# A change to a kernel

A Trainium2 kernel in Tile for eight cores. Each change is traced through the code before it is run; then its result is given, and at the end why.

## The inputs

From the reference program:

~~~python
D_MODEL = 1024
BATCH = 1
SEQ = 512
DEPTH = 2
HEAD_DIM = 64
GRID_W = 64
NEG_INF = -1e30
MLA_HEADS = 4
MLA_NOPE = 64
MLA_ROPE = 32
MLA_V = 64
Q_LORA = 256
KV_LORA = 128
ROPE_THETA = 10000.0
Q_BLOCK = 128
SWA_HEADS = 4
SWA_KV_HEADS = 2
SWA_HALF = 128
NA_HEADS = 4
NA_KH_MAX = 8
NA_KW = 16
DIL_CONFIGS = ((128, 1), (512, 4), (2048, 16))
DIL_GROUPS = 3
DIL_HEADS = 4
T5_BUCKETS = 32
T5_MAX_DIST = 1024
T5_HEADS = SWA_HEADS + DIL_GROUPS * DIL_HEADS
N_BRANCH = 4
BRANCH_W = 256
D_FF = 4 * D_MODEL
PLE_DIM = 256
SPLIT_WIDTHS = (Q_LORA, KV_LORA, MLA_ROPE,
                SWA_HEADS * HEAD_DIM, SWA_KV_HEADS * HEAD_DIM, SWA_KV_HEADS * HEAD_DIM,
                3 * NA_HEADS * HEAD_DIM, 3 * DIL_GROUPS * DIL_HEADS * HEAD_DIM,
                N_BRANCH * D_MODEL)
IN_COLS = sum(SPLIT_WIDTHS)
kernel_name = 'hybrid_gated_parallel_encoder'
_drawn_inputs = setup_float32
def setup_float32(seed: int = 0) -> dict:
    key = jax.random.key(0)
    ks = jax.random.split(key, 22)
    beta = (8 * DEPTH) ** -0.25
    def nrm(k, shape, scale):
        return jax.random.normal(k, shape, jnp.float32) * scale
    L = DEPTH
    return {
        'x': nrm(ks[0], (BATCH, SEQ, D_MODEL), 1.0),
        'p': nrm(ks[1], (DEPTH, BATCH, SEQ, PLE_DIM), 1.0),
        'ln_emb_g': 1.0 + nrm(ks[2], (D_MODEL,), 0.02),
        'ln_emb_b': nrm(ks[3], (D_MODEL,), 0.02),
        'rel_bias': nrm(ks[4], (T5_BUCKETS, T5_HEADS), 0.2),
        'w_in': nrm(ks[5], (L, D_MODEL, IN_COLS), D_MODEL ** -0.5),
        'mla_q_norm': 1.0 + nrm(ks[6], (L, Q_LORA), 0.02),
        'mla_w_uq': nrm(ks[7], (L, Q_LORA, MLA_HEADS * (MLA_NOPE + MLA_ROPE)), Q_LORA ** -0.5),
        'mla_kv_norm': 1.0 + nrm(ks[8], (L, KV_LORA), 0.02),
        'mla_w_ukv': nrm(ks[9], (L, KV_LORA, MLA_HEADS * (MLA_NOPE + MLA_V)), KV_LORA ** -0.5),
        'swa_sink': nrm(ks[10], (L, SWA_HEADS), 1.0),
        'na_rpb': nrm(ks[11], (L, NA_HEADS, 2 * NA_KH_MAX - 1, 2 * NA_KW - 1), 0.2),
        'w_branch': nrm(ks[12], (L, N_BRANCH, BRANCH_W, D_MODEL), BRANCH_W ** -0.5),
        'w_out': nrm(ks[13], (L, D_MODEL, D_MODEL), beta * D_MODEL ** -0.5),
        'ln1_g': 1.0 + nrm(ks[14], (L, D_MODEL), 0.02),
        'ln1_b': nrm(ks[15], (L, D_MODEL), 0.02),
        'w_ff1': nrm(ks[16], (L, D_MODEL, D_FF), beta * D_MODEL ** -0.5),
        'w_ff2': nrm(ks[17], (L, D_FF, D_MODEL), beta * D_FF ** -0.5),
        'w_ple': nrm(ks[18], (L, PLE_DIM, D_MODEL), beta * PLE_DIM ** -0.5),
        'w_ple_gate': nrm(ks[19], (L, D_MODEL, D_MODEL), D_MODEL ** -0.5),
        'ln2_g': 1.0 + nrm(ks[20], (L, D_MODEL), 0.02),
        'ln2_b': nrm(ks[21], (L, D_MODEL), 0.02),
    }
def setup_float32(seed=0):
    import zlib
    import numpy as np
    out = dict(_drawn_inputs(seed))
    spreads = {}
    factors = {'ln_emb_g': 2.865,
     'ln_emb_b': 2.749,
     'rel_bias': 8.0,
     'mla_q_norm': 8.0,
     'mla_kv_norm': 8.0,
     'swa_sink': 64.0,
     'na_rpb': 7.831}
    for name, (base, spread) in spreads.items():
        noise = np.random.default_rng([zlib.crc32(name.encode()), seed]).standard_normal(out[name].shape)
        drawn = base * np.exp(spread * noise) if base else spread * noise
        out[name] = jnp.asarray(drawn.astype(out[name].dtype))
    for name, factor in factors.items():
        out[name] = (out[name] * factor).astype(out[name].dtype)
    return out
def setup_inputs():
    return {k: jnp.asarray(v).astype(jnp.bfloat16) for k, v in setup_float32(0).items()}
~~~

## The kernel

This version passes the check below. Parts that the changes do not touch are left out, as marked.

~~~python
import numpy as np
from concourse import bass, mybir
BF = mybir.dt.bfloat16
F32 = mybir.dt.float32
F16 = mybir.dt.float16
ALU = mybir.AluOpType
ACT = mybir.ActivationFunctionType
AX = mybir.AxisListType
G8 = [list(range(8))]
C8 = ("core_a", "core_b", "hbm")
ALPHA = 4.0 ** 0.25
NEG = -1e30
def input_shard_spec():
    return {
        "x": (None, C8, None),
        "w_branch": (None, None, None, C8),
        "w_ff1": (None, None, C8),
        "w_ff2": (None, C8, None),
        "w_ple": (None, None, C8),
        "w_ple_gate": (None, None, C8),
    }
def _bf16(a):
    import ml_dtypes
    return np.ascontiguousarray(a).astype(ml_dtypes.bfloat16)
def _bucket(rel):
    n = np.abs(rel)
    big = 8 + (np.log(np.maximum(n, 1).astype(np.float32) / np.float32(8)) / np.float32(np.log(128.0)) * np.float32(8)).astype(np.int32)
    big = np.minimum(big, 15)
    return np.where(rel > 0, 16, 0) + np.where(n < 8, n, big)
def _tables():
    x = np.arange(1024)
    d = x - 511
    bk = _bucket(d)
    oh = np.zeros((2, 33, 3, 1024), np.float32)
    always = np.ones(1024, bool)
    ok = {
        (0, 0): None,
        (0, 1): np.abs(d) <= 128,
        (0, 2): None,
        (1, 0): (d % 4 == 0) & (np.abs(d) <= 256),
        (1, 1): np.abs(d) <= 64,
        (1, 2): (d % 16 == 0) & (np.abs(d) <= 1024),
    }
    for (p, s), m in ok.items():
        if m is None:
            oh[p, 32, s, :] = 0.0 if s == 0 else NEG
            continue
        oh[p, 32, s, ~m] = NEG
        for b in range(32):
            oh[p, b, s, m & (bk == b) & always] = 1.0
    c = np.arange(64)
    st = np.clip(c - 8, 0, 48)
    okc = (c[None, :] >= st[:, None]) & (c[None, :] < st[:, None] + 16)
    nm = np.where(okc, 0.0, NEG)
    na = np.zeros((2, 128, 512), np.float32)
    na[0] = np.tile(nm, (2, 8))
    fl = np.zeros((8, 128, 8), np.float32)
    for r in range(8):
        a = 1.0 - (r % 2)
        b = 1.0 - a
        fl[r, :, 0] = a
        fl[r, :, 1] = b
        fl[r, :, 2] = b * 0.125
        fl[r, :, 3] = a * (96.0 ** -0.5)
        fl[r, :, 4] = NEG * a
        fl[r, :, 5] = NEG * b
    inv = (np.float32(10000.0) ** (-np.arange(16, dtype=np.float32) / np.float32(16))).astype(np.float32)
    ang = np.arange(512, dtype=np.float32)[None, :] * inv[:, None]
    co, si = np.cos(ang), np.sin(ang)
    cs = np.concatenate([co, co, -si, si], 0)
    eye = np.eye(128)
    mk = np.zeros((128, 4, 128), np.float32)
    eu = np.zeros((128, 3, 128), np.float32)
    for part in range(2):
        for i in range(4):
            for u in range(3):
                mk[part * 12 + i * 3 + u, i, :] = -1.0
                eu[part * 12 + i * 3 + u, u, :] = 1.0
    cst = np.concatenate([eye, eye[::-1], mk.reshape(128, 512), eu.reshape(128, 384)], 1)
    return oh, na, fl, cs, cst
def kernel(tc, ins, outs):
    nc = tc.nc
    out = outs[0]
    oh_np, na_np, fl_np, cs_np, eye_np = _tables()
    oh_d = nc.inline_tensor(_bf16(oh_np.reshape(2, 33, 3072)), name="tbl_oh")
    na_d = nc.inline_tensor(_bf16(na_np), name="tbl_na")
    fl_d = nc.inline_tensor(fl_np, name="tbl_fl")
    cs_d = nc.inline_tensor(np.ascontiguousarray(cs_np.astype(np.float32)), name="tbl_cs")
    eye_d = nc.inline_tensor(_bf16(eye_np), name="tbl_eye")
    tq_d = nc.dram_tensor("toep", [8, 1024], BF)
    pid = nc.sync.partition_id()
    par = nc.sync.snap(pid % 2)
    hh = nc.sync.snap(pid // 2)
    h64 = nc.sync.snap(hh * 64)
    hp64 = nc.sync.snap((hh // 2) * 64)
    def B(v, lo, hi):
        return v.with_bounds(min_val=lo, max_val=hi)
    def sel(a, b):
        return nc.sync.snap(B(a + par * B(b - a, -8000, 8000), 0, 7900))
    offs = {}
# ... lines 101 to 110 left out
    with contextlib.ExitStack() as es:
        cp = es.enter_context(tc.sbuf_pool(name="const", bufs=1))
        wp = es.enter_context(tc.sbuf_pool(name="wts", bufs=1))
        ap = es.enter_context(tc.sbuf_pool(name="acts", bufs=1))
        tp = es.enter_context(tc.sbuf_pool(name="tmp", bufs=2))
        pp = es.enter_context(tc.psum_pool(name="ps", bufs=1))
        def psum(tag, shape=(128, 512), dt=F32):
            return pp.tile(list(shape), dt, tag=tag, name=tag, bufs={"m": 2, "s": 3, "o": 2, "g": 1}[tag])
        dma = nc.sync.dma_start
        adma = nc.scalar.dma_start
        V, S, T = nc.vector, nc.scalar, nc.tensor
        SYNC = mybir.DependencyInfo(mybir.DependencyClass.Sync, mybir.DependencyReason.DATA)
        def ldma(out, in_, after=None):
            d = nc.sync.dma_start(out=out, in_=in_)
            if after is not None:
                tc.add_manual_dep(d.ins, after.ins.name, SYNC, reason="hold the load back")
            return d
        def allgather(dst, src, pattern="R p f -> S p R f"):
            with tc.collective(replica_groups=G8, shared_outs=[dst], sems=1) as cc:
                (recv,) = cc.sems
                inc = cc.remote_dma_broadcast_einops(dst, src, remote_sem=recv, repeat=pattern)
                cc.wait_inc(recv, inc, acquire=[dst])
        def alltoall(dst, src, pattern="R p S f -> S p R f"):
            with tc.collective(replica_groups=G8, shared_outs=[dst], sems=1) as cc:
                (recv,) = cc.sems
                inc = cc.remote_dma_broadcast_einops(dst, src, remote_sem=recv, rearrange=pattern)
                cc.wait_inc(recv, inc, acquire=[dst])
        xt = ap.tile([64, 1024], BF, name="xt", tag="bigD")
        dma(xt[:], ins["x"][0, :, :])
        cst_b = cp.tile([128, 1152], BF, name="cst_b")
        adma(cst_b[:, 0:256], eye_d[:, 0:256])
        I, J = cst_b[:, 0:128], cst_b[:, 128:256]
        mmask = cst_b[:, 256:768]
        EU = [cst_b[:, 768 + 128 * u : 896 + 128 * u] for u in range(3)]
        lnrE = cp.tile([16, 128], BF, name="lnrE")
        for j, nm in enumerate(("ln_emb_g", "ln_emb_b")):
            adma(lnrE[8 * j : 8 * j + 8, :], ins[nm][:].rearrange("(a b) -> a b", b=128))
        scr = cp.tile([128, 8], F32, name="scr")
        nc.gpsimd.memset(scr[:], 1.0)
        def warm(func, after=None):
            S.activation(scr[0:1, 0:1], scr[0:1, 1:2] if after is None else after, func, scale=0.0)
        warm(ACT.Sqrt)
        fl = cp.tile([128, 8], F32, name="fl")
        adma(fl[:], fl_d[bass.ds(nc.scalar.partition_id(), 1), :, :].rearrange("o p f -> (o p) f"))
        fA, fB, fB8, fS, penA, penB = (fl[:, i : i + 1] for i in range(6))
        adma(cst_b[:, 256:1152], eye_d[:, 256:1152])
        lnr = cp.tile([64, 128], BF, name="lnr")
        for j, nm in enumerate(("ln1_g", "ln1_b", "ln2_g", "ln2_b")):
            adma(lnr[16 * j : 16 * j + 16, :], ins[nm][:, :].rearrange("l (a b) -> (l a) b", b=128))
        ones = cp.tile([128, 128], BF, name="ones")
        nc.gpsimd.memset(ones[:], 1.0)
        onem = cp.tile([128, 128], BF, name="onem")
        nc.gpsimd.memset(onem[:], 1.0 / 1024)
        W = []
        for l in range(2):
# ... lines 166 to 169 left out
            ):
                w[nm] = wp.tile(shp, BF, name=f"w{nm}{l}")
            W.append(w)
        def wcols(l, off, n):
            return ins["w_in"][l, :, bass.ds(off, n)].rearrange("(k p) c -> p k c", p=128)
        def load_x(l, after=None):
            w = W[l]
            w["x"] = wp.tile([128, 8, 448], BF, name=f"wx{l}", tag="wx")
            ldma(w["x"][:, :, 0:416], ins["w_in"][l, :, 0:416].rearrange("(k p) c -> p k c", p=128), after)
            nc.gpsimd.tensor_copy(w["x"][:, :, 416:432], w["x"][:, :, 400:416])
            nc.gpsimd.tensor_copy(w["x"][:, :, 432:448], w["x"][:, :, 384:400])
        def load_proj(l, after=None):
            w = W[l]
            for nm, n in (("qk0", 128), ("q", 128), ("k", 128), ("v", 192)):
                w[nm] = wp.tile([128, 8, n], BF, name=f"w{nm}{l}", tag=f"w{nm}")
            for nm, parts in (("q", ("q1", "q2")), ("k", ("k1", "k2")), ("qk0", ("q0", "k0")), ("v", ("v0", "v1", "v2"))):
                for j, o in enumerate(parts):
                    ldma(w[nm][:, :, j * 64 : j * 64 + 64], wcols(l, offs[o], 64), after)
        def load_mla(l, after=None):
            w = W[l]
            ldma(w["gq"][:], ins["mla_q_norm"][l, :].rearrange("(k p) -> p k", p=128), after)
            ldma(w["gkv"][:], ins["mla_kv_norm"][l, :].rearrange("(k p) -> p k", p=128), after)
            ldma(w["uq"][:, :, 0:96], ins["mla_w_uq"][l, :, bass.ds(hh * 96, 96)].rearrange("(k p) c -> p k c", p=128), after)
            nc.gpsimd.tensor_copy(w["uq"][:, :, 96:112], w["uq"][:, :, 80:96])
            nc.gpsimd.tensor_copy(w["uq"][:, :, 112:128], w["uq"][:, :, 64:80])
            ldma(w["ukv"][:], ins["mla_w_ukv"][l, :, bass.ds(hh * 128, 128)], after)
            nc.gpsimd.tensor_scalar(w["uq"][:], w["uq"][:], fA, None, op0=ALU.mult)
            nc.gpsimd.tensor_scalar(w["ukv"][:, 0:64], w["ukv"][:, 0:64], fA, None, op0=ALU.mult)
        def load_gates(l, after=None):
            W[l]["g"] = wp.tile([128, 8, 4, 128], BF, name=f"wg{l}", tag="wg")
            for n in range(4):
                ldma(W[l]["g"][:, :, n, :], wcols(l, pid * 128 + (4000 + 1024 * n), 128), after)
        def load_br(l, after=None):
            wb = ins["w_branch"]
            for n, (half, slot) in enumerate(((0, 0), (1, 0), (0, 1), (0, 2))):
                ldma(W[l]["br"][half * 64 : half * 64 + 64, slot, :, :], wb[l, n, :, :].rearrange("(h p) c -> p h c", p=64), after)
        def load_o(l, after=None):
            W[l]["o"] = wp.tile([128, 8, 1024], BF, name=f"wo{l}", tag="wo")
            for j in range(2):
                ldma(W[l]["o"][:, 4 * j : 4 * j + 4, :], ins["w_out"][l, 512 * j : 512 * j + 512, :].rearrange("(k p) c -> p k c", p=128), after)
        def load_ff(l, after1=None, after2=None):
            w = W[l]
            for nm, shp in (("f1", [128, 8, 512]), ("f2", [128, 4, 1024]), ("pg", [128, 8, 128])):
                w[nm] = wp.tile(shp, BF, name=f"w{nm}{l}", tag=f"w{nm}")
            ldma(w["f1"][:], ins["w_ff1"][l, :, :].rearrange("(k p) c -> p k c", p=128), after1)
            ldma(w["pg"][:], ins["w_ple_gate"][l, :, :].rearrange("(k p) c -> p k c", p=128), after1)
            ldma(w["f2"][:], ins["w_ff2"][l, :, :].rearrange("(k p) c -> p k c", p=128), after2 or after1)
        load_x(0)
        load_mla(0)
        cstb = ap.tile([128, 512], F32, name="cst_raw", tag="ah", bufs=2)
        csown = cp.tile([128, 64], F32, name="csown")
        dma(csown[64:128, :], cs_d[:, bass.ds(pid * 64, 64)])
        load_proj(0)
        oht = ap.tile([33, 3072], BF, name="oht", tag="bigB")
        dma(oht[:], oh_d[bass.ds(par, 1), :, :].rearrange("o p f -> (o p) f"))
        rb = cp.tile([33, 3], BF, name="rb")
        nc.gpsimd.memset(rb[:], 1.0)
        rbi = ins["rel_bias"]
        for u in range(3):
            off = nc.sync.snap(B(hh + par * (8, 4, 12)[u], 0, 15))
            with nc.allow_non_contiguous_dma(reason="one column of a small table"):
                dma(rb[0:32, u : u + 1], rbi[:, bass.ds(off, 1)])
        dma(cstb[64:128, :], cs_d[:, :])
        nam = ap.tile([128, 512], BF, name="nam", tag="nam")
        dma(nam[:], na_d[bass.ds(par, 1), :, :].rearrange("o p f -> (o p) f"))
        sk = cp.tile([128, 2], BF, name="sk")
# ... lines 236 to 238 left out
        sink = cp.tile([128, 2, 3], F32, name="sink")
        nc.gpsimd.memset(sink[:], NEG)
        def bc(t, n, m, inner):
            a = t.unsqueeze(2) if inner else t.unsqueeze(1)
            return a.to_broadcast([128, n, m])
        lncE = cp.tile([128, 16], F32, name="lncE")
        lnc = cp.tile([128, 64], F32, name="lnc")
        hall = ap.tile([128, 8, 512], F16, name="hall")
        hall4 = hall[:].rearrange("p k (r t) -> p k r t", t=64)
        def layernorm(z, g, b, name, split=True, send=True):
            zz = tp.tile([128, 512], BF, name="zz", bufs=1)
            for q in range(2):
                S.activation(zz[:, q * 256 : q * 256 + 256], z[:, q * 256 : q * 256 + 256], ACT.Square)
            st = psum("m")
            st2 = psum("m")
            for k in range(8):
                T.matmul(st[:, 0:64], lhsT=onem[:], rhs=z[:, k * 64 : k * 64 + 64], start=(k == 0), stop=(k == 7))
            for k in range(8):
                T.matmul(st2[:, 0:64], lhsT=onem[:], rhs=zz[:, k * 64 : k * 64 + 64], start=(k == 0), stop=(k == 7))
            mean = tp.tile([128, 64], F32, name="mean")
            V.tensor_copy(mean[:], st[:, 0:64])
            msq = tp.tile([128, 64], F32, name="msq")
            V.tensor_tensor(msq[:], mean[:], mean[:], op=ALU.mult)
            var = tp.tile([128, 64], F32, name="var")
            V.tensor_tensor(var[:], st2[:, 0:64], msq[:], op=ALU.subtract)
            V.tensor_scalar(var[:], var[:], 0.0, 1e-5, op0=ALU.max, op1=ALU.add)
            S.activation(var[:], var[:], ACT.Sqrt)
            z3 = z[:].rearrange("p (k t) -> p k t", t=64)
            zc = tp.tile([128, 8, 64], F32, name="zc", bufs=1)
            V.tensor_tensor(zc[:], z3, bc(mean[:], 8, 64, False), op=ALU.subtract)
            rs = tp.tile([128, 64], F32, name="rs")
            V.reciprocal(rs[:], var[:])
            V.tensor_tensor(zc[:], zc[:], bc(rs[:], 8, 64, False), op=ALU.mult)
            h = ap.tile([128, 8, 64], F16, name=name, tag="h", bufs=2)
            for k in range(4, 8):
                S.activation(h[:, k, :], zc[:, k, :], ACT.Identity, scale=g[:, k : k + 1], bias=b[:, k : k + 1])
            t_ = tp.tile([128, 4, 64], F32, name="lnt", bufs=1)
            V.tensor_tensor(t_[:], zc[:, 0:4], bc(g[:, 0:4], 4, 64, True), op=ALU.mult)
            V.tensor_tensor(h[:, 0:4], t_[:], bc(b[:, 0:4], 4, 64, True), op=ALU.add)
            hv = h[:].rearrange("p k t -> p (k t)")
            if send:
                allgather(hall4, h[:], "R p k t -> S p k R t")
            lo = None
            if split:
                lo = tp.tile([128, 8, 64], F16, name="hlo", bufs=1)
                V.tensor_tensor(t_[:], t_[:], bc(b[:, 0:4], 4, 64, True), op=ALU.add)
                V.tensor_tensor(lo[:, 0:4], t_[:], h[:, 0:4], op=ALU.subtract)
                zt = tp.tile([128, 4, 64], F32, name="lnu", bufs=1)
                for k in range(4, 8):
                    S.activation(zt[:, k - 4, :], zc[:, k, :], ACT.Identity, scale=g[:, k : k + 1], bias=b[:, k : k + 1])
                V.tensor_tensor(lo[:, 4:8], zt[:], h[:, 4:8], op=ALU.subtract)
            return hv, lo
        xps = psum("m", [128, 512], BF)
        for k in range(8):
            T.transpose(xps[:, k * 64 : k * 64 + 64], xt[:, k * 128 : k * 128 + 128], I[0:64, 0:64])
        zx = ap.tile([128, 512], BF, name="zx", tag="z")
        V.tensor_copy(zx[:], xps[:])
        lnp = psum("g", [128, 80], BF)
# ... lines 297 to 300 left out
        T.transpose(lnp[:, 16:80], lnr[:, :], I[0:64, 0:64])
        V.tensor_copy(lnc[:], lnp[:, 16:80])
        for l in range(2):
            V.tensor_scalar(sink[:, l, 1:2], sk[:, l : l + 1], fA, penB, op0=ALU.mult, op1=ALU.add)
        I16 = cp.tile([128, 128], F16, name="I16")
        nc.gpsimd.tensor_copy(I16[:], I)
        fBI = cp.tile([128, 128], F16, name="fBI")
        V.tensor_scalar(fBI[:], I, fB, None, op0=ALU.mult)
        selq = cp.tile([128, 128], BF, name="selq")
        nc.gpsimd.memset(selq[:], 0.0)
        V.tensor_scalar(selq[0:64, 0:64], I[0:64, 0:64], fB[0:64], None, op0=ALU.mult)
        selk = cp.tile([128, 128], BF, name="selk")
        nc.gpsimd.memset(selk[:], 0.0)
        V.tensor_scalar(selk[:, 0:64], I[:, 64:128], fB, None, op0=ALU.mult)
        rt = cp.tile([128, 512], F32, name="rt")
# ... lines 316 to 319 left out
        trow = ap.tile([1, 3, 1024], BF, name="trow", tag="bigC")
        for u in range(3):
            for c in range(2):
                tps = psum("o")
                T.matmul(tps[0:1, :], lhsT=rb[:, u : u + 1], rhs=oht[:, u * 1024 + c * 512 : u * 1024 + c * 512 + 512], start=True, stop=True)
                V.tensor_copy(trow[:, u, c * 512 : c * 512 + 512], tps[0:1, :])
        dma(tq_d[0:3, :], trow[0:1, :, :])
        dma(tq_d[3:4, :], trow[0:1, 2, :])
        with nc.allow_non_contiguous_dma(reason="small relative bias table"):
# ... lines 329 to 333 left out
        hank = ap.tile([128, 4, 896], BF, name="hank", tag="bigA")
        for u in range(4):
            dma(hank[:, u, :], bass.AP(tq_d, u * 1024, [[1, 128], [1, 896]]))
        bias = []
        for u in range(4):
            bt = cp.tile([128, 4, 512], BF, name=f"bias{u}")
            for i in range(4):
                bp = psum("o")
                T.matmul(bp[:], lhsT=J, rhs=hank[:, u, 384 - 128 * i : 896 - 128 * i], start=True, stop=(u < 2))
                if u >= 2:
                    T.matmul(bp[:], lhsT=I, rhs=nam[:], start=False, stop=True)
                if i % 2:
                    S.activation(bt[:, i, :], bp[:], ACT.Copy)
                else:
                    V.tensor_copy(bt[:, i, :], bp[:])
            bias.append(bt)
        load_gates(0)
        q0h = ap.tile([128, 512], F16, name="q0h")
        q0l = ap.tile([128, 512], F16, name="q0l")
        k0h = ap.tile([128, 512], F16, name="k0h")
        k0l = ap.tile([128, 512], F16, name="k0l")
        q1p = ap.tile([128, 512], F16, name="q1p")
        q2p = ap.tile([128, 512], F16, name="q2p")
        vt = ap.tile([128, 4, 3, 65], F16, name="vt")
        xn = ap.tile([128, 4, 64], F32, name="xn")
        yn = ap.tile([128, 13, 64], F16, name="yn")
        mxb = ap.tile([128, 128], BF, name="mxb")
# ... lines 361 to 363 left out
        zer = cp.tile([128, 128], BF, name="zer")
        nc.gpsimd.memset(zer[:], 0.0)
        ms = ap.tile([128, 2, 64], F32, name="ms")
        yt1 = ap.tile([128, 512], F16, name="yt1")
        yt2 = ap.tile([64, 512], F16, name="yt2")
        kk = ap.tile([128, 512], F16, name="kk")
        mrecv = ap.tile([128, 8, 64], F16, name="mrecv")
        precv = ap.tile([128, 8, 64], F16, name="precv")
        pw = []
        def ple_tables(after):
            pt = ap.tile([128, 2, 4, 256], BF, name="pt", tag="bigD")
            ldma(pt[:], ins["p"][:, 0, :, :].rearrange("l (i q) c -> q l i c", q=128), after)
            for l in range(2):
                ldma(W[l]["ple"][:], ins["w_ple"][l, :, :].rearrange("(k p) c -> p k c", p=128), after)
            pT = ap.tile([128, 2, 2, 512], BF, name="pT", tag="bigB")
            for l in range(2):
                for k in range(2):
                    ptp = psum("g", [128, 512], BF)
                    for i in range(4):
                        T.transpose(ptp[:, i * 128 : i * 128 + 128], pt[:, l, i, k * 128 : k * 128 + 128], I)
                    V.tensor_copy(pT[:, l, k, :], ptp[:])
                pwp = psum("g")
                for k in range(2):
                    T.matmul(pwp[:], lhsT=W[l]["ple"][:, k, :], rhs=pT[:, l, k, :], start=(k == 0), stop=(k == 1))
                pwt = cp.tile([128, 512], F16, name=f"pw{l}")
                S.activation(pwt[:], pwp[:], ACT.Copy, scale=0.5)
                pw.append(pwt)
        for l in range(2):
            w = W[l]
            def hk(k):
                return hall[:, k, :]
            def htok(k, i):
                return hall[:, k, i * 128 : i * 128 + 128]
            ah = ap.tile([128, 512], F32, name=f"ah{l}", tag="ah", bufs=2)
            nc.gpsimd.tensor_scalar(ah[:], h, ALPHA, None, op0=ALU.mult)
            with tc.high_priority():
# ... lines 400 to 406 left out
                csq = tp.tile([128, 192], BF, name="csq")
# ... lines 408 to 411 left out
                rka = tp.tile([128, 64], F32, name="rka")
                rkb = tp.tile([128, 64], F32, name="rkb")
# ... lines 414 to 425 left out
                xg = tp.tile([128, 2, 4, 64], F16, name="xg", bufs=1)
                S.activation(xg[:, 0], xn[:], ACT.Copy)
                V.tensor_tensor(xg[:, 1], xn[:], xg[:, 0], op=ALU.subtract)
                xall = ap.tile([128, 8, 512], F16, name="xall", tag="bigA")
                allgather(xall[:].rearrange("p a (r t) -> p a r t", t=64), xg[:].rearrange("p e a t -> p (e a) t"), "R p a t -> S p a R t")
            qps = psum("m")
# ... lines 432 to 435 left out
            kps = psum("m")
# ... lines 437 to 439 left out
            xps = psum("m")
            for k in range(8):
                T.matmul(xps[:], lhsT=w["qk0"][:, k, :], rhs=hk(k), start=(k == 0), stop=(k == 7))
            xo = tp.tile([128, 512], F16, name="xo", bufs=1)
            S.activation(xo[:], xps[:], ACT.Copy)
            with tc.high_priority():
# ... lines 446 to 453 left out
                qf = tp.tile([128, 512], F32, name="qf", bufs=1)
# ... lines 455 to 461 left out
            if l == 0:
                load_o(0, first)
                load_br(0, first)
                load_ff(0, first)
                load_mla(1, first)
                load_br(1, first)
            bs = [bias[0], bias[1], bias[2 + l]]
            qk = [[(q0h, k0h), (q0l, k0h), (q0h, k0l)], [(q1p, kk)], [(q2p, kk)]]
            mx = tp.tile([128, 4, 3], F32, name="mx", bufs=1)
            def span(u, i):
                return (max(0, i - 1) * 128, min(4, i + 2) * 128) if u == 1 else (0, 512)
            def rowmax(u):
                qt, kt_ = qk[u][0]
                for i in range(4):
                    a, b = span(u, i)
                    s_ = psum("s")
                    T.matmul(s_[:, a:b], lhsT=qt[:, i * 128 : i * 128 + 128], rhs=kt_[:, a:b], start=True, stop=True)
                    js = tp.tile([128, 512], BF, name="js")
                    V.tensor_tensor_reduce(js[:, a:b], s_[:, a:b], bs[u][:, i, a:b], 1.0, sink[:, l, u : u + 1], ALU.add, ALU.max, mx[:, i, u : u + 1])
            rowmax(0)
            rowmax(1)
            rowmax(2)
            mb = tp.tile([128, 4], F32, name="mb")
            V.reduce_max(mb[:], mx[:], axis=AX.X)
            mt = tp.tile([128, 4, 3], F32, name="mt")
# ... lines 487 to 492 left out
            mrow = tp.tile([128, 512], BF, name="mrow", bufs=1)
            V.tensor_tensor(mrow[:], mps[:], mmask, op=ALU.mult)
            es_ = tp.tile([128, 4, 3], F32, name="es")
            V.tensor_tensor(es_[:], sink[:, l, :].unsqueeze(1).to_broadcast([128, 4, 3]), mt[:], op=ALU.subtract)
            S.activation(es_[:], es_[:], ACT.Exp)
            vown = tp.tile([128, 4, 64], F16, name="vown", bufs=1)
            for i2 in range(2):
                vps = psum("m")
                for e in range(2):
                    for k in range(8):
                        T.matmul(vps[:, e * 192 : e * 192 + 192], lhsT=htok(k, 2 * i2 + e), rhs=w["v"][:, k, :], start=(k == 0), stop=(k == 7))
                vv = vps[:, 0:384].rearrange("p (e u c) -> p e u c", e=2, u=3)
                S.activation(vown[:, 2 * i2 : 2 * i2 + 2, :], vv[:, :, 0, :], ACT.Copy, scale=fB)
                V.tensor_copy(vt[:, 2 * i2 : 2 * i2 + 2, 1:3, 0:64], vv[:, :, 1:3, :])
            vup = psum("m")
            for i in range(4):
                T.matmul(vup[:, i * 64 : i * 64 + 64], lhsT=xall[:, 2, i * 128 : i * 128 + 128], rhs=w["ukv"][:, 64:128], start=True, stop=True)
            V.scalar_tensor_tensor(vt[:, :, 0, 0:64], vup[:, 0:256].rearrange("p (i c) -> p i c", i=4), fA, vown[:], op0=ALU.mult, op1=ALU.add)
            PTa = ap.tile([128, 3, 4, 512], F16, name="PTa", tag="bigD")
# ... lines 512 to 531 left out
            den = tp.tile([128, 4, 3], F32, name="den")
            for g_ in range(2):
                V.tensor_tensor(den[:, 2 * g_ : 2 * g_ + 2, :], opv[g_][:, :, :, 64], es_[:, 2 * g_ : 2 * g_ + 2, :], op=ALU.add)
            ds = tp.tile([128, 4], F32, name="ds")
            V.reduce_sum(ds[:], den[:], axis=AX.X)
            V.tensor_scalar(ds[:], ds[:], fB, None, op0=ALU.mult)
            f3 = tp.tile([128, 4, 3], F32, name="f3")
# ... lines 539 to 543 left out
            ynf = yn[:].rearrange("p a c -> p (a c)")
# ... lines 545 to 548 left out
            y2all = ap.tile([64, 8, 512], F16, name="y2all", tag="bigC")
# ... lines 550 to 555 left out
            V.tensor_copy(yt1[:], y1p[:])
            y1all = ap.tile([128, 8, 512], F16, name="y1all", tag="bigB")
            allgather(y1all[:], yt1[:])
            if l == 0:
                load_x(1, first)
                load_proj(1, first)
            tg = []
            for n in range(4):
                gp = psum("g")
                for k in range(8):
                    T.matmul(gp[:], lhsT=w["g"][:, k, n, :], rhs=hk(k), start=(k == 0), stop=(k == 7))
                t = ap.tile([128, 512], F16, name=f"tg{n}")
                S.activation(t[:], gp[:], ACT.Tanh, scale=0.5)
                tg.append(t)
            where = {0: (y1all, 0, 0, 0), 1: (y1all, 1, 0, 0), 2: (y2all, 0, 1, 0), 3: (y1all, 0, 2, 1)}
            acc = None
            for n in (2, 1, 0, 3):
# ... lines 573 to 577 left out
                gb = tp.tile([128, 512], F16, name="gb")
# ... lines 579 to 581 left out
                else:
                    na_ = tp.tile([128, 512], F16, name="acc", bufs=3)
# ... lines 584 to 587 left out
            zp = psum("m")
# ... lines 589 to 591 left out
            z = ap.tile([128, 512], F16, name="z1", tag="z")
            V.scalar_tensor_tensor(z[:], zp[:], 0.5, ah[:], op0=ALU.mult, op1=ALU.add)
            h1, _ = layernorm(z, lnc[:, 8 * l : 8 * l + 8], lnc[:, 16 + 8 * l : 24 + 8 * l], f"h1_{l}", split=False)
            ah1 = ap.tile([128, 512], F32, name=f"ah1{l}", tag="ah", bufs=2)
            nc.gpsimd.tensor_scalar(ah1[:], h1, ALPHA, None, op0=ALU.mult)
            f = ap.tile([128, 4, 512], BF, name="ff")
            for c in range(4):
# ... lines 599 to 603 left out
                rl = tp.tile([128, 512], BF, name="rl")
                S.activation(rl[:], fp[:], ACT.Relu)
                V.tensor_tensor(f[:, c, :], rl[:], rl[:], op=ALU.mult)
            if l == 0:
                ple_tables(first)
                load_gates(1, ff_first)
                load_o(1, ff_first)
# ... lines 611 to 613 left out
            pgt = tp.tile([128, 512], F16, name="pgt", bufs=1)
            S.activation(pgt[:], pgp[:], ACT.Tanh, scale=0.5)
            warm(ACT.Sqrt, pgt[0:1, 0:1])
            ple = tp.tile([128, 8, 64], F16, name="ple", bufs=1)
            V.scalar_tensor_tensor(ple[:].rearrange("p s t -> p (s t)"), pgt[:], 1.0, pw[l][:], op0=ALU.add, op1=ALU.mult)
            alltoall(precv[:], ple[:])
            res = ap.tile([128, 512], F32, name=f"res{l}", tag="res")
            nc.gpsimd.tensor_tensor(res[:], ah1[:], precv[:].rearrange("p k t -> p (k t)"), op=ALU.add)
            z2 = ap.tile([128, 512], F16, name="z2", tag="z")
            for hf in range(2):
                fo = ap.tile([128, 8, 4, 64], F16, name=f"fo{hf}", tag=("bigA", "bigD")[hf])
# ... lines 625 to 633 left out
                frecv = ap.tile([128, 8, 256], F16, name=f"frecv{hf}", tag=("bigB", "bigC")[hf])
# ... lines 635 to 640 left out
            if l == 0:
                load_ff(1, zsm)
# ... lines 643 to 645 left out
        ot = ap.tile([64, 1024], BF, name="ot")
        V.tensor_copy(ot[:], otp[:])
        oall = ap.tile([64, 8, 1024], BF, name="oall", tag="bigD")
# ... lines 649 to 651 left out
~~~

## The check

Each version is built for the chip and then run in the instruction-level simulator with its race detector on. The run must end, and the outputs must be finite and agree with the reference within bounds. A version can fail by a data race, a semaphore race, a deadlock, NaN or inf, wrong values, a read of memory that it has not written, or a refusal by the build. The simulator fills memory that was never written with NaN and refuses most reads of bytes that still belong to an earlier tile. Tile gives a tile its slot at its first write; tiles of one tag take their slots in the order in which the code first writes them, while other ready work may be reordered; a deadlock over slots is found when the kernel is built.

## Change 1, to the kernel above

~~~diff
--- before.py
+++ after.py
@@ -31,8 +31,7 @@
     x = np.arange(1024)
     d = x - 511
     bk = _bucket(d)
-    oh = np.zeros((2, 33, 3, 1024), np.float32)
-    always = np.ones(1024, bool)
+    oh = np.zeros((2, 99, 1024), np.float32)
     ok = {
         (0, 0): None,
         (0, 1): np.abs(d) <= 128,
@@ -43,11 +42,11 @@
     }
     for (p, s), m in ok.items():
         if m is None:
-            oh[p, 32, s, :] = 0.0 if s == 0 else NEG
+            oh[p, 96 + s, :] = 0.0 if s == 0 else NEG
             continue
-        oh[p, 32, s, ~m] = NEG
+        oh[p, 96 + s, ~m] = NEG
         for b in range(32):
-            oh[p, b, s, m & (bk == b) & always] = 1.0
+            oh[p, 32 * s + b, m & (bk == b)] = 1.0
     c = np.arange(64)
     st = np.clip(c - 8, 0, 48)
     okc = (c[None, :] >= st[:, None]) & (c[None, :] < st[:, None] + 16)
@@ -82,10 +81,13 @@
     nc = tc.nc
     out = outs[0]
     oh_np, na_np, fl_np, cs_np, eye_np = _tables()
-    oh_d = nc.inline_tensor(_bf16(oh_np.reshape(2, 33, 3072)), name="tbl_oh")
+    oh_d = nc.inline_tensor(_bf16(oh_np), name="tbl_oh")
     na_d = nc.inline_tensor(_bf16(na_np), name="tbl_na")
     fl_d = nc.inline_tensor(fl_np, name="tbl_fl")
     cs_d = nc.inline_tensor(np.ascontiguousarray(cs_np.astype(np.float32)), name="tbl_cs")
+    rb_np = np.zeros((99, 3), np.float32)
+    rb_np[96:99] = np.eye(3)
+    rb_d = nc.inline_tensor(_bf16(rb_np), name="tbl_rb")
     eye_d = nc.inline_tensor(_bf16(eye_np), name="tbl_eye")
     tq_d = nc.dram_tensor("toep", [8, 1024], BF)
     pid = nc.sync.partition_id()
@@ -118,6 +120,7 @@
             return pp.tile(list(shape), dt, tag=tag, name=tag, bufs={"m": 2, "s": 3, "o": 2, "g": 1}[tag])
         dma = nc.sync.dma_start
         adma = nc.scalar.dma_start
+        es.enter_context(tc.manual_schedule(engines={mybir.EngineType.PE}))
         V, S, T = nc.vector, nc.scalar, nc.tensor
         SYNC = mybir.DependencyInfo(mybir.DependencyClass.Sync, mybir.DependencyReason.DATA)
         def ldma(out, in_, after=None):
@@ -215,20 +218,20 @@
             ldma(w["pg"][:], ins["w_ple_gate"][l, :, :].rearrange("(k p) c -> p k c", p=128), after1)
             ldma(w["f2"][:], ins["w_ff2"][l, :, :].rearrange("(k p) c -> p k c", p=128), after2 or after1)
         load_x(0)
+        oht = ap.tile([99, 1024], BF, name="oht", tag="bigB")
+        dma(oht[:], oh_d[bass.ds(par, 1), :, :].rearrange("o p f -> (o p) f"))
+        rb = cp.tile([99, 3], BF, name="rb")
+        dma(rb[:], rb_d[:, :])
+        rbi = ins["rel_bias"]
+        for u in range(3):
+            off = nc.sync.snap(B(hh + par * (8, 4, 12)[u], 0, 15))
+            with nc.allow_non_contiguous_dma(reason="one column of a small table"):
+                dma(rb[32 * u : 32 * u + 32, u : u + 1], rbi[:, bass.ds(off, 1)])
         load_mla(0)
         cstb = ap.tile([128, 512], F32, name="cst_raw", tag="ah", bufs=2)
         csown = cp.tile([128, 64], F32, name="csown")
         dma(csown[64:128, :], cs_d[:, bass.ds(pid * 64, 64)])
         load_proj(0)
-        oht = ap.tile([33, 3072], BF, name="oht", tag="bigB")
-        dma(oht[:], oh_d[bass.ds(par, 1), :, :].rearrange("o p f -> (o p) f"))
-        rb = cp.tile([33, 3], BF, name="rb")
-        nc.gpsimd.memset(rb[:], 1.0)
-        rbi = ins["rel_bias"]
-        for u in range(3):
-            off = nc.sync.snap(B(hh + par * (8, 4, 12)[u], 0, 15))
-            with nc.allow_non_contiguous_dma(reason="one column of a small table"):
-                dma(rb[0:32, u : u + 1], rbi[:, bass.ds(off, 1)])
         dma(cstb[64:128, :], cs_d[:, :])
         nam = ap.tile([128, 512], BF, name="nam", tag="nam")
         dma(nam[:], na_d[bass.ds(par, 1), :, :].rearrange("o p f -> (o p) f"))
@@ -238,6 +241,7 @@
                 dma(sk[:, l : l + 1], ins["swa_sink"][l, bass.ds(hh, 1)].unsqueeze(0).to_broadcast([128, 1]))
         sink = cp.tile([128, 2, 3], F32, name="sink")
         nc.gpsimd.memset(sink[:], NEG)
+        load_gates(0)
         def bc(t, n, m, inner):
             a = t.unsqueeze(2) if inner else t.unsqueeze(1)
             return a.to_broadcast([128, n, m])
@@ -245,6 +249,10 @@
         lnc = cp.tile([128, 64], F32, name="lnc")
         hall = ap.tile([128, 8, 512], F16, name="hall")
         hall4 = hall[:].rearrange("p k (r t) -> p k r t", t=64)
+        def spin(n, rhs=None):
+            d = psum("g")
+            for _ in range(n):
+                T.matmul(d[:], lhsT=J, rhs=mmask if rhs is None else rhs, start=True, stop=True)
         def layernorm(z, g, b, name, split=True, send=True):
             zz = tp.tile([128, 512], BF, name="zz", bufs=1)
             for q in range(2):
@@ -255,6 +263,7 @@
                 T.matmul(st[:, 0:64], lhsT=onem[:], rhs=z[:, k * 64 : k * 64 + 64], start=(k == 0), stop=(k == 7))
             for k in range(8):
                 T.matmul(st2[:, 0:64], lhsT=onem[:], rhs=zz[:, k * 64 : k * 64 + 64], start=(k == 0), stop=(k == 7))
+            spin(8)
             mean = tp.tile([128, 64], F32, name="mean")
             V.tensor_copy(mean[:], st[:, 0:64])
             msq = tp.tile([128, 64], F32, name="msq")
@@ -278,6 +287,8 @@
             hv = h[:].rearrange("p k t -> p (k t)")
             if send:
                 allgather(hall4, h[:], "R p k t -> S p k R t")
+            if not split:
+                spin(10, hv)
             lo = None
             if split:
                 lo = tp.tile([128, 8, 64], F16, name="hlo", bufs=1)
@@ -293,13 +304,14 @@
             T.transpose(xps[:, k * 64 : k * 64 + 64], xt[:, k * 128 : k * 128 + 128], I[0:64, 0:64])
         zx = ap.tile([128, 512], BF, name="zx", tag="z")
         V.tensor_copy(zx[:], xps[:])
-        lnp = psum("g", [128, 80], BF)
+        lnp = psum("s", [128, 16], BF)
         T.transpose(lnp[:, 0:16], lnrE[:, :], I[0:16, 0:16])
         V.tensor_copy(lncE[:], lnp[:, 0:16])
         with tc.high_priority():
             h, hlo = layernorm(zx, lncE[:, 0:8], lncE[:, 8:16], "hE")
-        T.transpose(lnp[:, 16:80], lnr[:, :], I[0:64, 0:64])
-        V.tensor_copy(lnc[:], lnp[:, 16:80])
+        lnp2 = psum("s", [128, 64], BF)
+        T.transpose(lnp2[:], lnr[:, :], I[0:64, 0:64])
+        V.tensor_copy(lnc[:], lnp2[:])
         for l in range(2):
             V.tensor_scalar(sink[:, l, 1:2], sk[:, l : l + 1], fA, penB, op0=ALU.mult, op1=ALU.add)
         I16 = cp.tile([128, 128], F16, name="I16")
@@ -317,37 +329,35 @@
         V.tensor_scalar(rt[0:64, :], rt[0:64, :], fB8[0:64], None, op0=ALU.mult)
         V.tensor_scalar(rt[0:64, :], rt[0:64, :], fS[0:64], None, op0=ALU.add)
         V.tensor_scalar(rt[64:128, :], cstb[64:128, :], fS[64:128], None, op0=ALU.mult)
-        trow = ap.tile([1, 3, 1024], BF, name="trow", tag="bigC")
-        for u in range(3):
-            for c in range(2):
-                tps = psum("o")
-                T.matmul(tps[0:1, :], lhsT=rb[:, u : u + 1], rhs=oht[:, u * 1024 + c * 512 : u * 1024 + c * 512 + 512], start=True, stop=True)
-                V.tensor_copy(trow[:, u, c * 512 : c * 512 + 512], tps[0:1, :])
-        dma(tq_d[0:3, :], trow[0:1, :, :])
-        dma(tq_d[3:4, :], trow[0:1, 2, :])
+        trow = ap.tile([3, 1024], BF, name="trow", tag="bigC")
+        for c in range(2):
+            tps = psum("o")
+            T.matmul(tps[0:3, :], lhsT=rb[:], rhs=oht[:, c * 512 : c * 512 + 512], start=True, stop=True)
+            V.tensor_copy(trow[:, c * 512 : c * 512 + 512], tps[0:3, :])
+        dma(tq_d[0:3, :], trow[:, :])
+        dma(tq_d[3:4, :], trow[2:3, :])
         with nc.allow_non_contiguous_dma(reason="small relative bias table"):
             for l in range(2):
                 dst = tq_d[bass.ds(par * 2 + (2 + l), 1), :].rearrange("o x -> (o x)")
                 dst = dst[48 : 48 + 960].rearrange("(a b) -> a b", b=64)[:, 0:31]
                 src = ins["na_rpb"][l, bass.ds(hh, 1), :, :].rearrange("o a b -> (o a) b")
                 dma(dst, src)
-        hank = ap.tile([128, 4, 896], BF, name="hank", tag="bigA")
-        for u in range(4):
-            dma(hank[:, u, :], bass.AP(tq_d, u * 1024, [[1, 128], [1, 896]]))
         bias = []
-        for u in range(4):
-            bt = cp.tile([128, 4, 512], BF, name=f"bias{u}")
-            for i in range(4):
-                bp = psum("o")
-                T.matmul(bp[:], lhsT=J, rhs=hank[:, u, 384 - 128 * i : 896 - 128 * i], start=True, stop=(u < 2))
-                if u >= 2:
-                    T.matmul(bp[:], lhsT=I, rhs=nam[:], start=False, stop=True)
-                if i % 2:
-                    S.activation(bt[:, i, :], bp[:], ACT.Copy)
-                else:
-                    V.tensor_copy(bt[:, i, :], bp[:])
-            bias.append(bt)
-        load_gates(0)
+        def bias_tables():
+            hank = ap.tile([128, 4, 896], BF, name="hank", tag="bigD")
+            dma(hank[:], bass.AP(tq_d, 0, [[1, 128], [1024, 4], [1, 896]]))
+            for u in (0, 1, 2, 3):
+                bt = cp.tile([128, 4, 512], BF, name=f"bias{u}")
+                for i in range(4):
+                    bp = psum("o")
+                    T.matmul(bp[:], lhsT=J, rhs=hank[:, u, 384 - 128 * i : 896 - 128 * i], start=True, stop=(u < 2))
+                    if u >= 2:
+                        T.matmul(bp[:], lhsT=I, rhs=nam[:], start=False, stop=True)
+                    if i % 2:
+                        S.activation(bt[:, i, :], bp[:], ACT.Copy)
+                    else:
+                        V.tensor_copy(bt[:, i, :], bp[:])
+                bias.append(bt)
         q0h = ap.tile([128, 512], F16, name="q0h")
         q0l = ap.tile([128, 512], F16, name="q0l")
         k0h = ap.tile([128, 512], F16, name="k0h")
@@ -371,7 +381,7 @@
         precv = ap.tile([128, 8, 64], F16, name="precv")
         pw = []
         def ple_tables(after):
-            pt = ap.tile([128, 2, 4, 256], BF, name="pt", tag="bigD")
+            pt = ap.tile([128, 2, 4, 256], BF, name="pt", tag="bigC")
             ldma(pt[:], ins["p"][:, 0, :, :].rearrange("l (i q) c -> q l i c", q=128), after)
             for l in range(2):
                 ldma(W[l]["ple"][:], ins["w_ple"][l, :, :].rearrange("(k p) c -> p k c", p=128), after)
@@ -428,16 +438,40 @@
                 V.tensor_tensor(xg[:, 1], xn[:], xg[:, 0], op=ALU.subtract)
                 xall = ap.tile([128, 8, 512], F16, name="xall", tag="bigA")
                 allgather(xall[:].rearrange("p a (r t) -> p a r t", t=64), xg[:].rearrange("p e a t -> p (e a) t"), "R p a t -> S p a R t")
-            qps = psum("m")
+            tg = []
+            def gate(n):
+                gp = psum("g")
+                for k in range(8):
+                    T.matmul(gp[:], lhsT=w["g"][:, k, n, :], rhs=hk(k), start=(k == 0), stop=(k == 7))
+                t = ap.tile([128, 512], F16, name=f"tg{n}")
+                S.activation(t[:], gp[:], ACT.Tanh, scale=0.5)
+                tg.append(t)
+            bs = [bias[0], bias[1], bias[2 + l]] if l else []
+            qk = [[(q0h, k0h), (q0l, k0h), (q0h, k0l)], [(q1p, kk)], [(q2p, kk)]]
+            mx = tp.tile([128, 4, 3], F32, name="mx", bufs=1)
+            def span(u, i):
+                return (max(0, i - 1) * 128, min(4, i + 2) * 128) if u == 1 else (0, 512)
+            def rowmax(u):
+                qt, kt_ = qk[u][0]
+                for i in range(4):
+                    a, b = span(u, i)
+                    s_ = psum("s")
+                    T.matmul(s_[:, a:b], lhsT=qt[:, i * 128 : i * 128 + 128], rhs=kt_[:, a:b], start=True, stop=True)
+                    js = tp.tile([128, 512], BF, name="js")
+                    V.tensor_tensor_reduce(js[:, a:b], s_[:, a:b], bs[u][:, i, a:b], 1.0, sink[:, l, u : u + 1], ALU.add, ALU.max, mx[:, i, u : u + 1])
+            qps = psum("s")
             for k in range(8):
                 T.matmul(qps[:], lhsT=w["q"][:, k, :], rhs=hk(k), start=(k == 0), stop=(k == 7))
             S.activation(q1p[0:64, :], qps[0:64, :], ACT.Copy, scale=0.125)
             V.tensor_scalar(q2p[64:128, :], qps[64:128, :], 0.125, None, op0=ALU.mult)
-            kps = psum("m")
+            kps = psum("s")
             for k in range(8):
                 T.matmul(kps[:], lhsT=w["k"][:, k, :], rhs=hk(k), start=(k == 0), stop=(k == 7))
             S.activation(kk[:], kps[:], ACT.Copy)
-            xps = psum("m")
+            if l == 1:
+                rowmax(1)
+                rowmax(2)
+            xps = psum("s")
             for k in range(8):
                 T.matmul(xps[:], lhsT=w["qk0"][:, k, :], rhs=hk(k), start=(k == 0), stop=(k == 7))
             xo = tp.tile([128, 512], F16, name="xo", bufs=1)
@@ -460,27 +494,34 @@
                 nc.gpsimd.tensor_copy(k0h[64:128, :], xall[64:128, 3, :])
                 nc.gpsimd.tensor_copy(k0l[64:128, :], xall[64:128, 7, :])
             if l == 0:
+                load_br(0, first)
                 load_o(0, first)
-                load_br(0, first)
                 load_ff(0, first)
-                load_mla(1, first)
-                load_br(1, first)
-            bs = [bias[0], bias[1], bias[2 + l]]
-            qk = [[(q0h, k0h), (q0l, k0h), (q0h, k0l)], [(q1p, kk)], [(q2p, kk)]]
-            mx = tp.tile([128, 4, 3], F32, name="mx", bufs=1)
-            def span(u, i):
-                return (max(0, i - 1) * 128, min(4, i + 2) * 128) if u == 1 else (0, 512)
-            def rowmax(u):
-                qt, kt_ = qk[u][0]
-                for i in range(4):
-                    a, b = span(u, i)
-                    s_ = psum("s")
-                    T.matmul(s_[:, a:b], lhsT=qt[:, i * 128 : i * 128 + 128], rhs=kt_[:, a:b], start=True, stop=True)
-                    js = tp.tile([128, 512], BF, name="js")
-                    V.tensor_tensor_reduce(js[:, a:b], s_[:, a:b], bs[u][:, i, a:b], 1.0, sink[:, l, u : u + 1], ALU.add, ALU.max, mx[:, i, u : u + 1])
+            else:
+                load_o(1, first)
+                load_ff(1, first)
+            vown = tp.tile([128, 4, 64], F16, name="vown", bufs=1)
+            for i2 in range(2):
+                vps = psum("m")
+                for e in range(2):
+                    for k in range(8):
+                        T.matmul(vps[:, e * 192 : e * 192 + 192], lhsT=htok(k, 2 * i2 + e), rhs=w["v"][:, k, :], start=(k == 0), stop=(k == 7))
+                vv = vps[:, 0:384].rearrange("p (e u c) -> p e u c", e=2, u=3)
+                S.activation(vown[:, 2 * i2 : 2 * i2 + 2, :], vv[:, :, 0, :], ACT.Copy, scale=fB)
+                V.tensor_copy(vt[:, 2 * i2 : 2 * i2 + 2, 1:3, 0:64], vv[:, :, 1:3, :])
+            vup = psum("m")
+            for i in range(4):
+                T.matmul(vup[:, i * 64 : i * 64 + 64], lhsT=xall[:, 2, i * 128 : i * 128 + 128], rhs=w["ukv"][:, 64:128], start=True, stop=True)
+            V.scalar_tensor_tensor(vt[:, :, 0, 0:64], vup[:, 0:256].rearrange("p (i c) -> p i c", i=4), fA, vown[:], op0=ALU.mult, op1=ALU.add)
+            if l == 0:
+                ple_tables(None)
+                bias_tables()
+                bs[:] = [bias[0], bias[1], bias[2]]
+                rowmax(1)
+                rowmax(2)
             rowmax(0)
-            rowmax(1)
-            rowmax(2)
+            gate(0)
+            gate(1)
             mb = tp.tile([128, 4], F32, name="mb")
             V.reduce_max(mb[:], mx[:], axis=AX.X)
             mt = tp.tile([128, 4, 3], F32, name="mt")
@@ -495,19 +536,6 @@
             es_ = tp.tile([128, 4, 3], F32, name="es")
             V.tensor_tensor(es_[:], sink[:, l, :].unsqueeze(1).to_broadcast([128, 4, 3]), mt[:], op=ALU.subtract)
             S.activation(es_[:], es_[:], ACT.Exp)
-            vown = tp.tile([128, 4, 64], F16, name="vown", bufs=1)
-            for i2 in range(2):
-                vps = psum("m")
-                for e in range(2):
-                    for k in range(8):
-                        T.matmul(vps[:, e * 192 : e * 192 + 192], lhsT=htok(k, 2 * i2 + e), rhs=w["v"][:, k, :], start=(k == 0), stop=(k == 7))
-                vv = vps[:, 0:384].rearrange("p (e u c) -> p e u c", e=2, u=3)
-                S.activation(vown[:, 2 * i2 : 2 * i2 + 2, :], vv[:, :, 0, :], ACT.Copy, scale=fB)
-                V.tensor_copy(vt[:, 2 * i2 : 2 * i2 + 2, 1:3, 0:64], vv[:, :, 1:3, :])
-            vup = psum("m")
-            for i in range(4):
-                T.matmul(vup[:, i * 64 : i * 64 + 64], lhsT=xall[:, 2, i * 128 : i * 128 + 128], rhs=w["ukv"][:, 64:128], start=True, stop=True)
-            V.scalar_tensor_tensor(vt[:, :, 0, 0:64], vup[:, 0:256].rearrange("p (i c) -> p i c", i=4), fA, vown[:], op0=ALU.mult, op1=ALU.add)
             PTa = ap.tile([128, 3, 4, 512], F16, name="PTa", tag="bigD")
             ops = [psum("o"), psum("o")]
             for o in ops:
@@ -541,6 +569,7 @@
             ynv = yn[:, 0:12, :].rearrange("p (i u) c -> p i u c", u=3)
             for g_ in range(2):
                 V.tensor_tensor(ynv[:, 2 * g_ : 2 * g_ + 2], opv[g_][:, :, :, 0:64], f3[:, 2 * g_ : 2 * g_ + 2, :].unsqueeze(3).to_broadcast([128, 2, 3, 64]), op=ALU.mult)
+            gate(2)
             ynf = yn[:].rearrange("p a c -> p (a c)")
             y2p = psum("s")
             for i in range(4):
@@ -553,20 +582,11 @@
                 T.matmul(y1p[:, i * 128 : i * 128 + 128], lhsT=ynf[:, i * 192 : i * 192 + 128], rhs=I16[:], start=True, stop=False)
                 T.matmul(y1p[:, i * 128 : i * 128 + 128], lhsT=ynf[:, i * 192 + 64 : i * 192 + 192], rhs=fBI[:], start=False, stop=False)
                 T.matmul(y1p[:, i * 128 : i * 128 + 128], lhsT=ynf[:, i * 192 + 128 : i * 192 + 256], rhs=fBI[:], start=False, stop=True)
+            gate(3)
             V.tensor_copy(yt1[:], y1p[:])
             y1all = ap.tile([128, 8, 512], F16, name="y1all", tag="bigB")
             allgather(y1all[:], yt1[:])
-            if l == 0:
-                load_x(1, first)
-                load_proj(1, first)
-            tg = []
-            for n in range(4):
-                gp = psum("g")
-                for k in range(8):
-                    T.matmul(gp[:], lhsT=w["g"][:, k, n, :], rhs=hk(k), start=(k == 0), stop=(k == 7))
-                t = ap.tile([128, 512], F16, name=f"tg{n}")
-                S.activation(t[:], gp[:], ACT.Tanh, scale=0.5)
-                tg.append(t)
+            spin(14)
             where = {0: (y1all, 0, 0, 0), 1: (y1all, 1, 0, 0), 2: (y2all, 0, 1, 0), 3: (y1all, 0, 2, 1)}
             acc = None
             for n in (2, 1, 0, 3):
@@ -585,6 +605,7 @@
                     acc = na_
             warm(ACT.Sqrt, acc[0:1, 0:1])
             alltoall(mrecv[:], acc[:].rearrange("p (s t) -> p s t", t=64))
+            spin(8, acc[:])
             zp = psum("m")
             for kt in range(8):
                 for r in range(8):
@@ -605,9 +626,11 @@
                 S.activation(rl[:], fp[:], ACT.Relu)
                 V.tensor_tensor(f[:, c, :], rl[:], rl[:], op=ALU.mult)
             if l == 0:
-                ple_tables(first)
+                load_x(1, ff_first)
+                load_proj(1, ff_first)
+                load_mla(1, ff_first)
+                load_br(1, ff_first)
                 load_gates(1, ff_first)
-                load_o(1, ff_first)
             pgp = psum("g")
             for k in range(8):
                 T.matmul(pgp[:], lhsT=w["pg"][:, k, :], rhs=hk(k), start=(k == 0), stop=(k == 7))
@@ -638,8 +661,6 @@
                     zsm = T.matmul(zs[:, 0:256], lhsT=I16[:], rhs=frecv[:, r, :], start=(r == 0), stop=(r == 7))
                 V.tensor_tensor(z2[:, hf * 256 : hf * 256 + 256], zs[:, 0:256], res[:, hf * 256 : hf * 256 + 256], op=ALU.add)
             h, hlo = layernorm(z2, lnc[:, 32 + 8 * l : 40 + 8 * l], lnc[:, 48 + 8 * l : 56 + 8 * l], f"h2_{l}", split=(l == 0), send=(l == 0))
-            if l == 0:
-                load_ff(1, zsm)
         otp = psum("m", [64, 1024], F16)
         for k in range(8):
             T.transpose(otp[:, k * 128 : k * 128 + 128], h[:, k * 64 : k * 64 + 64], I16[:])
~~~

### Trace

1. The hunks, in order:
 - `_tables`: `oh` becomes (2, 99, 1024), with bucket rows at `32*s+b` and mask rows at `96+s`.
 - Constants: new `tbl_rb`, 99x3, with identity in rows 96..98.
 - `tc.manual_schedule` is entered for PE.
 - `oht`/`rb` loads move before `load_mla(0)`; `oht` becomes [99,1024], tag bigB. `load_gates(0)` moves up.
 - `spin(n)`: dummy matmuls into tag g (one bank), called in `layernorm`, after the `y1all` gather and after the `mrecv` exchange.
 - `lnp` moves from g to s, and is split in two.
 - `trow` becomes [3,1024]; `hank` moves from bigA to bigD with one DMA; bias building becomes a function.
 - `pt` moves from bigD to bigC.
 - `gate(n)`, `rowmax`, `qps`, `kps` and `xps` (now tag s) move; the value block and `ple_tables` come earlier.
 - Weight loads for layer 1 move.

2. Do the new tables give the same Toeplitz rows? Output row u is the sum over 99 partitions of `rb[k,u]*oh[k,x]`. `rb[32u:32u+32, u]` holds the bias column and other bucket entries stay 0 from `tbl_rb`; `rb[96+u,u]` is 1. For parity 0, u=0: row 96 is 0 and bucket rows 0..31 are 0, giving 0. For u=1: where `~m`, row 97 is NEG and buckets are 0, so the result is NEG; where m holds, one bucket is 1. For u=2, row 98 is NEG everywhere. Cross terms are 0 times a finite -1e30, hence zero, not NaN. `always` was all true, so removing it changes nothing. The values agree.

3. Are the operands legal, and are all bytes written? `dma(rb[:], rb_d[:, :])` covers all 99x3, then three DMAs overwrite column slices; they touch one tile, so Tile orders the write-after-write pairs by semaphore. The contraction is 99 partitions from 0, output `tps[0:3, :]` is 512 fp32, one bank. `trow[:, c*512...]` is written at partitions 0..2 from PSUM partitions 0..2. `tq_d[0:3]` takes it all and `tq_d[3:4]` takes partition 2 by DMA, which may start anywhere. Rows 0..3 are written in full.

4. Does `bass.AP(tq_d, 0, [[1,128],[1024,4],[1,896]])` stay in bounds and wait for its writers? Largest index is 127+3*1024+895 = 4094, below 8192. In each row the reach is 127+895 = 1022, inside 1024. With `par` 0 the patches land in rows 2 and 3; with `par` 1 in rows 4 and 5, which are not read. Both the patches and the read name `tq_d` in program order, so the tracked access history gives the wait. The SBUF side puts partitions in dim 0, as the Trainium skill's DMA page requires.

5. Tag order, bigD: `xt`, `hank`, `PTa`, `fo1`, `PTa`, `fo1`, `oall`. `xt` is last read by the PE transposes at the start. `hank` is 4*896*2 = 7168 bytes against `PTa` 12288; its last readers are the bias matmuls in layer 0, printed before `PTa`. No slot cycle there.
 bigC: `trow`, `pt`, `y2all`, `frecv1`. `trow` is released by its two DMAs; `pt` (4096 bytes) by PE transposes before `y2all`.
 bigB: `oht`, `pT`, `y1all`, `frecv0`. `pT` is read by the `pwp` matmuls, before `y1all`.
 bigA: `xall`, then `fo0`. In each case the earlier tile's readers precede the next writer in the code. No tag's maximum grows.

6. With PE in written order, can one g bank block it? In the first `layernorm`, `spin(8)` takes g. Had `lnp` stayed there, its second transpose, after the layernorm, would keep the bank live across the spin; both pieces are now tag s, each released by its own copy (`lncE`, `lnc`). The spin tile has PE writers only, so its release waits on nothing else. `ptp` frees after `V.tensor_copy(pT...)`, `pwp` after the Copy activation, each gate after its Tanh. None of those consumers needs a later PE instruction.

7. Is `spin` itself sound? All matmuls write the same bank with `start=True`; the PSUM page states that matmul writes land in issue order, and nothing reads the bank. Operands: `J` is written by the first constant DMA and `mmask` by `adma(cst_b[:, 256:1152]...)`, both earlier. `hv` and `acc[:]` are fp16 [128,512] against bf16 `J`; the mix already occurs as `onem` times fp16 `z1` in `layernorm`. `hv` is fully written by eight k slices, `acc` before its exchange.

8. Tag s with three banks: `qps`, `kps`, then (layer 1) four `s_` tiles per `rowmax`, then `xps`. `qps` frees after the `q1p` and `q2p` copies, `kps` after `kk`, each `s_` after its reduce. The reduces need `sink`, `bias`, `js` and `mx`, all available. `rowmax(1)` reads `q1p` and `kk`, just written; the other half of `q1p` comes from lines left out, as it did before.

9. Does layer 0 use `bs` empty? `bs = []`, then `bias_tables()` fills `bias`, `bs[:]` gets three entries, and only then do the `rowmax` calls run. In layer 1 `bias` has four entries when `bs` is built. `pw` gets two entries from `ple_tables` before `pw[l]`. `tg` is filled by gates 0,1,2,3 in that order, so `tg[n]` matches. All four precede the use loop.

10. Value block moved up: `vup` reads `xall[:, 2]` after the gather and `w["ukv"]`; `vt` in layer 1 must follow layer 0's reads, which come earlier on PE. The m tag has two banks: `vps`, `vps`, `vup`, each freed by copies that need only loaded data.

11. Loads: `load_x(1)`, `load_proj(1)`, `load_mla(1)`, `load_br(1)` and `load_gates(1)` follow the feed-forward matmuls, so layer 0's reads of `wx`, `wq`, `wg` come first. `load_o(1, first)` and `load_ff(1, first)` come in layer 1 after all layer 0 readers and before layer 1's uses. `first` is bound in left-out lines but is already used at this point for layer 0, so the name exists, and the instruction it names is earlier on either layer. `ple_tables(None)` skips the dependency by the `is not None` test.

12. Does a gate placed between the `y1p` matmuls and `V.tensor_copy(yt1[:], y1p[:])` block? The tag of `y1p` is in left-out lines; even if it were g, the copy depends only on matmuls already issued, so the gate merely waits. Collectives keep their order on all cores; no spin adds a remote dependency. The gates read `hall` before the `h1` gather overwrites it.

13. Forecast: no fault follows from the printed lines. The riskiest new element is fixed PE order over the single g bank, closed by moving `lnp` to s and by every g consumer being independent of later PE work. Remaining doubt lies in the left-out tags.

Verdict before the run: it passes the check (chance of passing: 85 in 100).

### Result

The version passed the check.

## Why change 1 passed

A near version deadlocked:

~~~text
concourse.bass_interp.DeadlockException: Deadlock detected!
Tile g_235 (needed by I-236, InstMatmult from kernel.py::255) is waiting for a slot of tag 'g' (without tag= or offset=, a tile's tag is its name) of pool 'ps' (bufs=1); all of that tag's slots are held by g_211.
If the tiles on a line above must be live at the same time, raise bufs= for their tag or give some of them another tag.
Core 0, ins I-237, InstMatmult from kernel.py::255 deadlocked waiting for instruction I-236, InstMatmult from kernel.py::255 to start in instruction I-237
[cut]
~~~

From that version to this one:

~~~diff
--- before.py
+++ after.py
@@ -305,11 +305,12 @@
         zx = ap.tile([128, 512], BF, name="zx", tag="z")
         V.tensor_copy(zx[:], xps[:])
-        lnp = psum("g", [128, 80], BF)
+        lnp = psum("s", [128, 16], BF)
         T.transpose(lnp[:, 0:16], lnrE[:, :], I[0:16, 0:16])
         V.tensor_copy(lncE[:], lnp[:, 0:16])
         with tc.high_priority():
             h, hlo = layernorm(zx, lncE[:, 0:8], lncE[:, 8:16], "hE")
-        T.transpose(lnp[:, 16:80], lnr[:, :], I[0:64, 0:64])
-        V.tensor_copy(lnc[:], lnp[:, 16:80])
+        lnp2 = psum("s", [128, 64], BF)
+        T.transpose(lnp2[:], lnr[:, :], I[0:64, 0:64])
+        V.tensor_copy(lnc[:], lnp2[:])
         for l in range(2):
             V.tensor_scalar(sink[:, l, 1:2], sk[:, l : l + 1], fA, penB, op0=ALU.mult, op1=ALU.add)
@@ -381,5 +382,5 @@
         pw = []
         def ple_tables(after):
-            pt = ap.tile([128, 2, 4, 256], BF, name="pt", tag="bigD")
+            pt = ap.tile([128, 2, 4, 256], BF, name="pt", tag="bigC")
             ldma(pt[:], ins["p"][:, 0, :, :].rearrange("l (i q) c -> q l i c", q=128), after)
             for l in range(2):
@@ -514,4 +515,5 @@
             V.scalar_tensor_tensor(vt[:, :, 0, 0:64], vup[:, 0:256].rearrange("p (i c) -> p i c", i=4), fA, vown[:], op0=ALU.mult, op1=ALU.add)
             if l == 0:
+                ple_tables(None)
                 bias_tables()
                 bs[:] = [bias[0], bias[1], bias[2]]
@@ -585,6 +587,4 @@
             y1all = ap.tile([128, 8, 512], F16, name="y1all", tag="bigB")
             allgather(y1all[:], yt1[:])
-            if l == 0:
-                ple_tables(first)
             spin(14)
             where = {0: (y1all, 0, 0, 0), 1: (y1all, 1, 0, 0), 2: (y2all, 0, 1, 0), 3: (y1all, 0, 2, 1)}
~~~

The place where the change could most easily have broken is the pair of transposes around the first `layernorm`. PE is in `manual_schedule`, so its instructions keep written order, and `layernorm` now contains `spin(8)`, whose tile `d = psum("g")` needs the only bank of tag g. What keeps it right is `lnp = psum("s", [128, 16], BF)` with a separate `lnp2`: nothing live across the spin holds g.

The near version wrote `lnp = psum("g", [128, 80], BF)` and transposed into `lnp[:, 16:80]` after the `layernorm` call. The bank stayed held until `V.tensor_copy(lnc[:], lnp[:, 16:80])`, yet the spin matmul in front of that transpose needed it. The message fits: g_235, needed by I-236, waits while g_211 holds the only slot. It names no variable, but counting by the diff's hunk headers, line 255 is the `T.matmul` inside `spin`, so g_235 is the spin tile; `lnp` is the only tile of g printed before the first spin, so g_211 is `lnp`.

The original kernel also had `lnp` on g, but no spin inside `layernorm` asked for that bank, and PE was not held to written order. The deciding rule comes from the code (`"g": 1`, `manual_schedule`) and the message. Found at build, the near deadlock yields no program for a chip.

The trace in hindsight. Step 6 covers the printed deadlock: one live g tile across `spin(8)` blocks, and the move of `lnp` to s removes it. Step 7 is false in "`hv` is fully written by eight k slices": four activations write k = 4..7 and one `V.tensor_tensor` writes `h[:, 0:4]`, five instructions. Step 10 is false in "copies that need only loaded data": the instruction freeing `vup` also reads the computed `vown`, and its matmuls read the gathered `xall`. Steps 5, 8, 11, 12 and 13 rested partly on left-out lines; the binding of `first` in step 11 is a guess. The pass settles these doubts for the build and the simulator.

To carry over. When PE is pinned to written order and new matmuls take a tile of a one-buffer PSUM tag, check that no earlier tile of that tag has a PE write still to come after them.
